# A change to a kernel

A Trainium2 kernel in Tile. Each change is traced through the code before it is run; then its result is given, and at the end why.

## The inputs

From the reference program:

~~~python
D_MODEL = 2048
BATCH = 1
SEQ = 512
DEPTH = 1
D_MIX = D_MODEL
D_CONV = D_MIX // 2
CONV_WIDTH = 3
N_HEADS = 8
HEAD_DIM = 128
D_ATTN = N_HEADS * HEAD_DIM
N_KV_HEADS = 2
GQA_GROUP = N_HEADS // N_KV_HEADS
D_KV = N_KV_HEADS * HEAD_DIM
N_BRANCH = 3
CMP_LEN = 32
CMP_STRIDE = 16
CMP_HIDDEN = 256
SLC_LEN = 64
N_SLC = 16
WINDOW = 512
Q_BLOCK = 128
ROPE_THETA = 10000.0
D_FF = 4 * D_MODEL
EPS = 1e-6
FORCE_BONUS = 1e4
D_IN = 3 * D_CONV + D_ATTN + 2 * N_BRANCH * D_KV + N_BRANCH * N_HEADS
kernel_name = "hybrid_shortconv_nsa_adaln_block"
_drawn_inputs = setup_inputs
def setup_inputs(seed: int = 0) -> dict:
    key = jax.random.key(seed)
    ks = jax.random.split(key, 24)
    f32 = jnp.float32
    def nrm(k, shape, s):
        return jax.random.normal(k, shape, f32) * s
    L = DEPTH
    return {
        "x": nrm(ks[0], (BATCH, SEQ, D_MODEL), 1.0),
        "c": nrm(ks[1], (BATCH, D_MODEL), 1.0),
        "w_ada": nrm(ks[2], (L, D_MODEL, 6 * D_MODEL), 0.5 * D_MODEL ** -0.5),
        "b_ada": nrm(ks[3], (L, 6 * D_MODEL), 0.02),
        "norm1_g": 1.0 + nrm(ks[4], (L, D_MODEL), 0.02),
        "w_in": nrm(ks[5], (L, D_MODEL, D_IN), D_MODEL ** -0.5),
        "conv_w": nrm(ks[6], (L, CONV_WIDTH, D_CONV), CONV_WIDTH ** -0.5),
        "conv_b": nrm(ks[7], (L, D_CONV), 0.02),
        "cmp_pe_k": nrm(ks[8], (L, CMP_LEN, HEAD_DIM), 0.1),
        "cmp_pe_v": nrm(ks[9], (L, CMP_LEN, HEAD_DIM), 0.1),
        "cmp_w1_k": nrm(ks[10], (L, CMP_LEN * HEAD_DIM, CMP_HIDDEN), (CMP_LEN * HEAD_DIM) ** -0.5),
        "cmp_w2_k": nrm(ks[11], (L, CMP_HIDDEN, HEAD_DIM), CMP_HIDDEN ** -0.5),
        "cmp_w1_v": nrm(ks[12], (L, CMP_LEN * HEAD_DIM, CMP_HIDDEN), (CMP_LEN * HEAD_DIM) ** -0.5),
        "cmp_w2_v": nrm(ks[13], (L, CMP_HIDDEN, HEAD_DIM), CMP_HIDDEN ** -0.5),
        "gnorm_conv_g": 1.0 + nrm(ks[14], (L, D_CONV), 0.02),
        "gnorm_attn_g": 1.0 + nrm(ks[15], (L, D_ATTN), 0.02),
        "w_out": nrm(ks[16], (L, D_MIX, D_MODEL), D_MIX ** -0.5),
        "norm2_g": 1.0 + nrm(ks[17], (L, D_MODEL), 0.02),
        "w_ff1": nrm(ks[18], (L, D_MODEL, D_FF), D_MODEL ** -0.5),
        "w_ff2": nrm(ks[19], (L, D_FF, D_MODEL), D_FF ** -0.5),
        "normf_g": 1.0 + nrm(ks[20], (D_MODEL,), 0.02),
    }
def setup_inputs(seed=0):
    import zlib
    import numpy as np
    out = dict(_drawn_inputs(seed))
    spreads = {}
    factors = {'norm1_g': 7.133,
     'conv_b': 191.53,
     'cmp_pe_k': 8.0,
     'cmp_pe_v': 13.234,
     'gnorm_conv_g': 112.316,
     'gnorm_attn_g': 109.901,
     'norm2_g': 18.091,
     'normf_g': 24.011}
    for name, (base, spread) in spreads.items():
        noise = np.random.default_rng([zlib.crc32(name.encode()), seed]).standard_normal(out[name].shape)
        drawn = base * np.exp(spread * noise) if base else spread * noise
        out[name] = __import__('jax').numpy.asarray(drawn.astype(out[name].dtype))
    for name, factor in factors.items():
        out[name] = (out[name] * factor).astype(out[name].dtype)
    return out
~~~

## The kernel

This version passes the check below. Parts that the changes do not touch are left out, as marked.

~~~python
import math
from contextlib import ExitStack
import concourse.bass as bass
import concourse.tile as tile
from concourse import mybir
from concourse._compat import with_exitstack
F32 = mybir.dt.float32
F32R = mybir.dt.float32r
BF16 = mybir.dt.bfloat16
AF = mybir.ActivationFunctionType
OP = mybir.AluOpType
AX = mybir.AxisListType
P = 128
T = 512
D = 2048
NK = D // P
HD = 128
NG = 2
NR = 4
NQ = T // P
NCMP = (T - 32) // 16 + 1
EPS = 1e-6
NEG = -1e30
SCALE = HD ** -0.5
BLOB = 1072
SLOT = 1032
NMAIN = 29
NSIDE = 7
PACE_B1 = [1, 1, 1, 2, 1, 1, 1, 2]
PACE_A2 = [1, 1, 1, 2, 1, 0, 0, 0]
PACE_B2 = [1, 1, 1, 1, 1, 1, 1, 1]
V_BADA, V_N1, V_CW, V_CB, V_GC, V_GA, V_N2, V_NF, V_END = 0, 96, 112, 136, 144, 152, 160, 176, 192
C_COS, C_SIN, C_ID, C_MASK, C_CMASK, C_ROW, C_END = 0, 512, 1024, 1152, 1280, 1408, 1409
M_SH1, M_SC1, M_G1, M_SH2, M_SC2, M_G2 = range(6)
@with_exitstack
def hybrid_layer(ctx: ExitStack, tc: tile.TileContext, a, out):
    nc = tc.nc
    PSUM = bass.MemoryType.PSUM
    consts = ctx.enter_context(tc.tile_pool(name="consts", bufs=1))
    small = ctx.enter_context(tc.tile_pool(name="small", bufs=4))
    mainp = ctx.enter_context(tc.tile_pool(name="mainp", bufs=NMAIN))
    dram = ctx.enter_context(tc.tile_pool(name="dram", bufs=1, space=bass.MemoryType.DRAM))
    front = ExitStack()
    attc = front.enter_context(tc.tile_pool(name="attc", bufs=1))
    stage = front.enter_context(tc.tile_pool(name="stage", bufs=2))
    def slot(dtype=F32, name="m"):
        return mainp.tile([P, SLOT], dtype, name=name, tag="m")
    def pair(dtype=F32, name="m"):
        return slot(dtype, name)[:, :2 * T].rearrange("p (a b) -> p a b", a=2)
    def temp(shape=(P, T), dtype=F32, name="t"):
        return small.tile(list(shape), dtype, name=name, tag="t", bufs=5)
    def accum(name="sacc"):
        return small.tile([P, T], F32, name=name, tag="acc2k", bufs=2)
    def load(src, cols=1024):
        raw = stage.tile([P, BLOB], F32, name="raw", bufs=3)
        nc.sync.dma_start(out=raw[:, :cols], in_=src)
        return raw
    def weights(src, cols=1024, spare=False):
        raw = load(src, cols)
        if spare:
            wh, wl = slot(F32R, name="swh"), slot(F32R, name="swl")
        else:
            wh = stage.tile([P, BLOB], F32R, name="wh")
            wl = stage.tile([P, BLOB], F32R, name="wl")
        nc.scalar.activation(wh[:, :cols], raw[:, :cols], AF.Copy)
        nc.vector.tensor_tensor(out=wl[:, :cols], in0=raw[:, :cols], in1=wh[:, :cols].bitcast(F32),
                                op=OP.subtract)
        return wh, wl
    def split(dst, src):
        nc.scalar.activation(dst[:, 0], src, AF.Copy)
        nc.vector.tensor_tensor(out=dst[:, 1], in0=src, in1=dst[:, 0].bitcast(F32), op=OP.subtract)
    def mm3(ps, lh, ll, rh, rl, start, stop, more=False):
        nc.tensor.matmul(ps, lh, rh, start=start, stop=False, skip_group_check=more)
        nc.tensor.matmul(ps, lh, rl, start=False, stop=False, skip_group_check=more)
        nc.tensor.matmul(ps, ll, rh, start=False, stop=stop, skip_group_check=more)
    cs = [pair(name="cs") for _ in range(2)]
    for i in range(2):
        src = a["c"][:, i * 1024:(i + 1) * 1024]
        nc.sync.dma_start(out=cs[i].rearrange("p a b -> p (a b)"),
                          in_=bass.AP(tensor=src.tensor, offset=src.offset, ap=[[0, P], [1, 1024]]))
    vec = consts.tile([P, V_END], F32, name="vec")
    nc.sync.dma_start(out=vec, in_=a["vec"][:, :V_END])
    xs = []
    for i in range(NK // 2):
        x2 = pair(name="x2")
        nc.sync.dma_start(out=x2, in_=a["xt"][i])
        xs.append(x2)
    ident = consts.tile([P, P], F32, name="ident")
    nc.sync.dma_start(out=ident, in_=a["cst"][:, C_ID:C_MASK])
    cst = attc.tile([P, C_END - C_MASK], F32, name="cst")
    nc.sync.dma_start(out=cst, in_=a["cst"][:, C_MASK:])
    cmask = cst[:, C_CMASK - C_MASK:C_ROW - C_MASK].rearrange("p (b n) -> p b n", b=NQ)
    rowv = cst[:, C_ROW - C_MASK:]
    ident_r = attc.tile([P, P], F32R, name="ident_r")
    mask_r = attc.tile([P, P], F32R, name="mask_r")
    rot = pair(name="rot")
    cos, sin = rot[:, 0], rot[:, 1]
    ones = consts.tile([P, P], F32, name="ones")
    nc.vector.memset(ones, 1.0)
    eps = consts.tile([P, 1], F32, name="eps")
    nc.vector.memset(eps, EPS)
    mod = consts.tile([P, 96], F32, name="mod")
    aff = consts.tile([P, 2 * NK], F32, name="aff")
    for i in range(2):
        th = pair(name="th")
        nc.scalar.activation(th, cs[i], AF.Tanh, scale=0.5)
        nc.vector.tensor_scalar(th, th, 1.0, 0.5, op0=OP.add, op1=OP.mult)
        nc.vector.tensor_tensor(out=cs[i], in0=cs[i], in1=th, op=OP.mult)
    nc.scalar.activation(small.tile([P, 1], F32, name="junk"), eps, AF.Sqrt)
    def ada(n, early=False):
        acc = small.tile([P, 2], F32, name="acc")
        for i in range(2):
            if early:
                w = slot(name="wa")[:, :1024]
                nc.sync.dma_start(out=w, in_=a["w_ada"][2 * n + i])
            else:
                w = load(a["w_ada"][2 * n + i])[:, :1024]
            scr = temp([P, 1024], BF16, name="scr")
            nc.vector.scalar_tensor_tensor(out=scr, in0=w, scalar=1.0,
                                           in1=cs[i].rearrange("p a b -> p (a b)"),
                                           op0=OP.mult, op1=OP.mult, accum_out=acc[:, i:i + 1])
        nc.vector.scalar_tensor_tensor(out=mod[:, n:n + 1], in0=acc[:, 0:1], scalar=acc[:, 1:2],
                                       in1=vec[:, V_BADA + n:V_BADA + n + 1], op0=OP.add, op1=OP.add)
    def col(which, k):
        return mod[:, which * NK + k:which * NK + k + 1]
    def row_norm(bank, square, width, dst, t0=0, t1=NQ):
        total = bank()
        for t in range(t0, t1):
            nc.tensor.matmul(total[:, t:t + 1], square[:, t * P:(t + 1) * P], ones[:, 0:1],
                             start=True, stop=True)
        row_bcast(bank, total[:, t0:t1], width, dst[:, t0 * P:t1 * P])
    def row_bcast(bank, total, width, dst):
        n = total.shape[-1]
        rs = small.tile([P, NQ], F32, name="rs")[:, :n]
        nc.scalar.activation(rs, total, AF.Sqrt, scale=1.0 / width, bias=eps)
        nc.vector.reciprocal(rs, rs)
        dg = temp([P, NQ, P], name="dg")[:, :n]
        nc.vector.tensor_tensor(out=dg, in0=ident[:, None, :].to_broadcast([P, n, P]),
                                in1=rs[:, :, None].to_broadcast([P, n, P]), op=OP.mult)
        ps = bank()
        nc.tensor.matmul(ps[:, :n * P], ones, dg.rearrange("p a b -> p (a b)"), start=True, stop=True)
        nc.scalar.activation(dst, ps[:, :n * P], AF.Copy)
    def modulated(dst, x, k, which, sh):
        t = temp(name="tmod")[:, :x.shape[-1]]
        nc.scalar.activation(t, x, AF.Identity, scale=aff[:, which * NK + k:which * NK + k + 1],
                             bias=col(sh, k))
        split(dst, t)
    def scale_col(which, k, sc, g):
        nc.vector.scalar_tensor_tensor(out=aff[:, which * NK + k:which * NK + k + 1], in0=col(sc, k),
                                       scalar=1.0, in1=vec[:, g + k:g + k + 1], op0=OP.add, op1=OP.mult)
    proj = ExitStack()
    side = proj.enter_context(tc.tile_pool(name="side", bufs=NSIDE, reuse_waits="tile"))
    psp = proj.enter_context(tc.tile_pool(name="psp", bufs=8, space=PSUM))
    def bank():
        return psp.tile([P, T], F32, name="ps")
    for i in range(NK // 2):
        sq = pair(name="sq2")
        nc.scalar.activation(sq, xs[i], AF.Square)
        if i == 0:
            sx = sq
        else:
            nc.vector.tensor_tensor(out=sx, in0=sx, in1=sq, op=OP.add)
    nc.vector.tensor_tensor(out=sx[:, 0], in0=sx[:, 0], in1=sx[:, 1], op=OP.add)
    rb = accum("rb")
    row_norm(bank, sx[:, 0], D, rb)
    def outer(ps, k, src, first, last, per=8, cut=0):
        wh, wl = weights(src)
        for n in range(per):
            s = slice((cut * per + n) * P, (cut * per + n + 1) * P)
            mm3(ps[n], wh[:, s], wl[:, s], hs[k][:, 0], hs[k][:, 1], first, last)
    hs = []
    part = {}
    todo = [w * NK + k for k in range(8, NK) for w in (M_SC1, M_SH1)]
    todo += [M_G1 * NK + k for k in range(NK)] + [w * NK + k for k in range(NK) for w in (M_SC2, M_SH2)] \
        + [M_G2 * NK + k for k in range(NK)]
    def more_ada(n, early=True):
        for _ in range(min(n, len(todo))):
            ada(todo.pop(0), early)
    for half in range(2):
        for grp in range(2):
            ps = [bank() for _ in range(8)]
            for k in range(8 * half, 8 * half + 8):
                if grp == 0:
                    x = xs[k // 2][:, k % 2]
                    nc.vector.tensor_tensor(out=x, in0=x, in1=rb, op=OP.mult)
                    if half == 0:
                        ada(M_SC1 * NK + k, True)
                        ada(M_SH1 * NK + k, True)
                    else:
                        more_ada(PACE_A2[k - 8], True)
                    scale_col(0, k, M_SC1, V_N1)
                    h = side.tile([P, 2, T], F32R, name="h") if k < NSIDE else pair(F32R, name="h_m")
                    modulated(h, x, k, 0, M_SH1)
                    hs.append(h)
                else:
                    more_ada((PACE_B1 if half == 0 else PACE_B2)[k % 8], True)
                outer(ps, k, a["w_kv"][k] if grp == 0 else a["w_cv"][k], k % 8 == 0, k % 8 == 7)
            for n in range(8):
                if half == 0:
                    if n % 2 == 0:
                        pp = pair(name="part")
                    part[grp, n] = pp[:, n % 2]
                    nc.scalar.activation(part[grp, n], ps[n], AF.Copy)
                else:
                    nc.vector.tensor_tensor(out=part[grp, n], in0=ps[n], in1=part[grp, n], op=OP.add)
        if half == 0:
            nc.scalar.activation(ident_r, ident, AF.Copy)
            nc.scalar.activation(mask_r, cst[:, :C_CMASK - C_MASK], AF.Copy)
            nc.sync.dma_start(out=rot, in_=a["cst"][:, C_COS:C_ID].rearrange("p (a b) -> p a b", a=2))
    def rope(dst, ps):
        t = pair(name="rt")
        nc.vector.tensor_tensor(out=t[:, 0], in0=ps, in1=cos, op=OP.mult)
        nc.vector.tensor_tensor(out=t[0:64, 1], in0=ps[64:128], in1=sin[64:128], op=OP.mult)
        nc.vector.tensor_tensor(out=t[64:128, 1], in0=ps[0:64], in1=sin[0:64], op=OP.mult)
        nc.vector.tensor_tensor(out=dst, in0=t[:, 0], in1=t[:, 1], op=OP.add)
    def rope_split(dst, ps, scale):
        t = temp(name="rs2")
        rope(t, ps)
        nc.scalar.activation(dst[:, 0], t, AF.Copy, scale=scale)
        nc.vector.scalar_tensor_tensor(out=dst[:, 1], in0=t, scalar=scale, in1=dst[:, 0].bitcast(F32),
                                       op0=OP.mult, op1=OP.subtract)
    kc = pair(name="kc")
    vc = [part[0, 2], part[0, 3]]
    for g in range(NG):
        rope(kc[:, g], part[0, g])
    kwin = [pair(F32R, name="kwin") for _ in range(NG)]
    kslc = [attc.tile([P, 2, 32 + T], F32R, name=f"kslc{g}") for g in range(NG)]
    for g in range(NG):
        rope_split(kslc[g][:, :, 32:], part[0, 4 + g], 1.0)
        rope_split(kwin[g], part[0, 6 + g], 1.0)
    background = []
    def tick():
        if background:
            try:
                next(background[0])
            except StopIteration:
                background.pop(0)
    def project(src, tiles):
        ps = bank()
        for half in range(2):
            wh, wl = weights(src(half))
            for j in range(8):
                k = half * 8 + j
                s = slice(j * P, (j + 1) * P)
                mm3(ps, wh[:, s], wl[:, s], tiles[k][:, 0], tiles[k][:, 1], k == 0, k == NK - 1)
            tick()
            more_ada(1)
        return ps
    vcmp = attc.tile([P, NG, 2, P], F32R, name="vcmp")
    cw2 = pair(name="cw2").rearrange("p a b -> p (a b)")[:, :576]
    nc.sync.dma_start(out=cw2, in_=a["vec"][:, V_END:])
    def compress(which, src):
        pe = cw2[:, which * 32:which * 32 + 32]
        w2 = [cw2[:, 64 + (which * 2 + i) * P:64 + (which * 2 + i + 1) * P] for i in range(2)]
# ... lines 255 to 288 left out
        nc.scalar.activation(tt, tt, AF.Tanh, scale=math.sqrt(2.0 / math.pi))
# ... lines 290 to 334 left out
        nc.scalar.activation(z, v, AF.Identity, scale=cw[2], bias=vec[:, V_CB + j:V_CB + j + 1])
# ... lines 336 to 350 left out
    gates = attc.tile([P, NQ, NG, NR, 3], F32, name="gates")
# ... lines 352 to 376 left out
    def head(n):
        q = pair(F32R, name="q")
        rope_split(q, raws[n], SCALE)
        qs.append(q)
    def mixed(j):
        y = ys[j // 2][:, j % 2]
        nc.vector.scalar_tensor_tensor(out=y, in0=y, scalar=vec[:, V_GC + j:V_GC + j + 1], in1=rc,
                                       op0=OP.mult, op1=OP.mult)
        m = pair(F32R, name="mix")
        split(m, y)
        mix.append(m)
    def between():
        for n in range(NR):
            head(n)
            yield
        for j in range(8):
            mixed(j)
            if j % 2:
                yield
# ... lines 396 to 419 left out
    pa = att.enter_context(tc.tile_pool(name="pa", bufs=8, reuse_waits="tile"))
    psw = att.enter_context(tc.tile_pool(name="psw", bufs=2, space=PSUM, reuse_waits="tile"))
    pss = att.enter_context(tc.tile_pool(name="pss", bufs=3, space=PSUM, reuse_waits="tile"))
    pst = att.enter_context(tc.tile_pool(name="pst", bufs=2, space=PSUM, reuse_waits="tile"))
    psv = att.enter_context(tc.tile_pool(name="psv", bufs=1, space=PSUM, reuse_waits="tile"))
    ssq = attc.tile([P, NG, NQ], F32, name="ssq")
    x1 = []
    def out_conv(m):
        if m % 2 == 0:
            x1.append(pair(name="x1"))
            out_conv.x = load(a["xt"][m // 2].rearrange("p a b -> p (a b)"))
        ps = psw.tile([P, T], F32, name="pw")
        wh, wl = weights(a["w_oc"][m])
        for k in range(8):
            s = slice(k * P, (k + 1) * P)
            mm3(ps, wh[:, s], wl[:, s], mix[k][:, 0], mix[k][:, 1], k == 0, k == 7)
        nc.vector.scalar_tensor_tensor(out=x1[m // 2][:, m % 2], in0=ps, scalar=col(M_G1, m),
                                       in1=out_conv.x[:, (m % 2) * T:(m % 2 + 1) * T],
                                       op0=OP.mult, op1=OP.add)
    def attention(g, qb):
        L = (qb + 1) * P
        qc = slice(qb * P, (qb + 1) * P)
        probs = {}
        pcx = attc.tile([P, NR + 3, 32], F32, name="pc", bufs=2)
# ... lines 444 to 446 left out
        for b in (1, 2):
# ... lines 448 to 451 left out
            nm = small.tile([P, NR], F32, name="nm")
            sm = small.tile([P, NR], F32, name="sm")
            cf = small.tile([P, NR], F32, name="cf")
            for r in range(NR):
                q = qs[g * NR + r]
                s = pss.tile([P, T], F32, name="s")
# ... lines 458 to 463 left out
                p = pa.tile([P, T], F32, name="p")
# ... lines 465 to 474 left out
        if L == T:
            s = pss.tile([P, T], F32, name="s")
# ... lines 477 to 482 left out
        nm = small.tile([P, NR], F32, name="nm")
        sm = small.tile([P, NR], F32, name="sm")
        cf = small.tile([P, NR], F32, name="cf")
# ... lines 486 to 496 left out
        pv = psv.tile([P, T], F32, name="pv")
        for b in (1, 2):
            for kb in range(qb + 1):
                pt = pst.tile([P, T], F32, name="pt")
                for r in range(NR):
                    nc.tensor.transpose(pt[:, r * P:(r + 1) * P], probs[b, r][:, kb * P:(kb + 1) * P], ident)
                tt = pa.tile([P, 2, T], F32R, name="tt", bufs=3)
# ... lines 504 to 506 left out
            if b == 1:
                pt = pst.tile([P, T], F32, name="pt")
# ... lines 509 to 511 left out
                tt = pa.tile([P, 2, T], F32R, name="tt", bufs=3)
                split(tt, pt)
                mm3(pv, vcmp[:, g, 0], vcmp[:, g, 1], tt[:, 0], tt[:, 1], False, False)
        sq = temp(name="sq")
# ... lines 516 to 518 left out
        sr = attc.tile([P, P], F32, name="sr")
        nc.vector.tensor_reduce(out=sr, in_=sq.rearrange("p (r t) -> p t r", r=NR), axis=AX.X, op=OP.add)
        st = pst.tile([P, T], F32, name="pt")
# ... lines 522 to 539 left out
    tot = small.tile([P, NQ], F32, name="tot")
    nc.vector.tensor_tensor(out=tot, in0=ssq[:, 0], in1=ssq[:, 1], op=OP.add)
    ra = accum("rc")
    row_bcast(lambda: pst.tile([P, T], F32, name="pt"), tot, 1024, ra)
# ... lines 544 to 557 left out
    ffp = ffn.enter_context(tc.tile_pool(name="ffp", bufs=2, reuse_waits="tile"))
    psf = ffn.enter_context(tc.tile_pool(name="psf", bufs=8, space=PSUM, reuse_waits="tile"))
    HT = T // 2
    LO, HI = slice(0, HT), slice(HT, T)
    halves = (LO, HI)
    whole = slice(0, T)
    def bankf():
        return psf.tile([P, T], F32, name="pf")
    def raw_blob(src):
        raw = ffp.tile([P, 1024], F32, name="rw", bufs=6)
        nc.sync.dma_start(out=raw, in_=src)
        return raw
    def hl_tile():
        t = ffp.tile([P, 2, 1024], F32R, name="hl", bufs=3)
        return t[:, 0], t[:, 1]
    def hilo(dst, src):
        nc.scalar.activation(dst[0], src, AF.Copy)
        nc.vector.tensor_tensor(out=dst[1], in0=src, in1=dst[0].bitcast(F32), op=OP.subtract)
        return dst
    def square_into(sacc, xm, c, first):
        if first:
            nc.scalar.activation(sacc[:, c], xm, AF.Square)
        else:
            sq = temp(name="sq")[:, c]
            nc.scalar.activation(sq, xm, AF.Square)
            nc.vector.tensor_tensor(out=sacc[:, c], in0=sacc[:, c], in1=sq, op=OP.add)
    def residual(ps, m, c):
        xm = x1[m // 2][:, m % 2, c]
        nc.vector.scalar_tensor_tensor(out=xm, in0=ps[:, c], scalar=col(M_G1, m), in1=xm,
                                       op0=OP.mult, op1=OP.add)
        square_into(sacc, xm, c, m == 0)
    x1d = [dram.tile([P, 2, T], F32, name=f"x1d{i}") for i in range(NK // 2)]
# ... lines 590 to 592 left out
        wh, wl = hilo(hl_tile(), raw_blob(a["w_oa"][k]))
# ... lines 594 to 601 left out
    for i in range(8):
        if i < 3:
            dst = hl_tile()
        elif i == 3:
            dst = [ffp.tile([P, 1024], F32R, name="sg", bufs=2) for _ in range(2)]
        elif i == 4:
            dst = [ffp.tile([P, 2, 2, HT], F32R, name="gt", bufs=3).rearrange("p a b c -> p (a b c)")
# ... lines 609 to 613 left out
    def late_out(hf):
        c = halves[hf]
        for i in range(8):
            wh, wl = kept[i]
            for k in range(8):
                s = slice(k * P, (k + 1) * P)
                mm3(pm[i][:, c], wh[:, s], wl[:, s], mixa[k][:, 0, c], mixa[k][:, 1, c], k == 0, k == 7)
            residual(pm[i], 8 + i, c)
            if i % 2:
                j = 4 + i // 2
                nc.gpsimd.dma_start(out=x1d[j][:, :, c], in_=x1[j][:, :, c])
# ... lines 625 to 627 left out
    def tslot():
        return slot(F32R, name="tk")[:, :4 * HT].rearrange("p (k h t) -> p k h t", k=2, h=2)
    def tsplit(dst, src):
        nc.scalar.activation(dst[:, :, 0], src, AF.Copy)
        nc.vector.tensor_tensor(out=dst[:, :, 1], in0=src, in1=dst[:, :, 0].bitcast(F32), op=OP.subtract)
    def sub(dst, x, y, op=OP.subtract):
        nc.vector.tensor_tensor(out=dst, in0=x, in1=y, op=op)
    def normed(kp, hf):
        c = halves[hf]
        x = x1[kp]
        t = temp((P, 2, HT), name="xr")
        nc.vector.tensor_tensor(out=t, in0=x[:, :, c], in1=r2[:, None, c].to_broadcast([P, 2, HT]),
                                op=OP.mult)
        for u in range(2):
            k = 2 * kp + u
            nc.scalar.activation(x[:, u, c], t[:, u], AF.Identity, scale=aff[:, NK + k:NK + k + 1],
                                 bias=col(M_SH2, k))
    def low_tokens():
        row_norm(bankf, sacc, D, r2, 0, 2)
        for kp in range(8):
            normed(kp, 0)
            for u, i in ((0, B1), (1, B2)):
                if kp % 2 == 0:
                    tok[i][kp // 2] = tslot()
                split(tok[i][kp // 2][:, kp % 2], x1[kp][:, u, LO])
# ... lines 653 to 672 left out
    def operands(raw, only=None):
        a11, a21, a22, a12 = raw
        s1, s2 = [ffp.tile([P, 1024], F32, name="sg", bufs=2) for _ in range(2)]
# ... lines 676 to 692 left out
        yield hilo(hl_tile(), a22)
    def run(ps, w, toks, first, last, base=0, n=8):
        wh, wl = w
        for k in range(n):
            s = slice((base + k) * P, (base + k + 1) * P)
            t = toks[k // 2][:, k % 2]
            mm3(ps[:, :HT], wh[:, s], wl[:, s], t[:, 0], t[:, 1], first and k == 0, last and k == n - 1, True)
    CHAIN = {B1: ("a", True, False), U6: ("b", True, False), T5: ("c", True, False),
             B2: ("a", False, True), T7: ("b", False, False), B3: ("c", False, True),
             T4: ("b", False, True)}
    gd = [[[dram.tile([P, 2, 2, HT], F32R, name=f"g{f}_{i}_{j}") for j in range(2)] for i in range(7)]
          for f in range(8)]
    g12d = [dram.tile([P, 2, 2, HT], F32R, name=f"g7_{j}") for j in range(2)]
    pre = {}
    def snapshot(p):
        p1 = ffp.tile([P, HT], F32, name="p1", bufs=3)
        nc.scalar.activation(p1, pre[p][0][:, :HT], AF.Copy)
        pre[p].append(p1)
    def ahead(p, i):
        w = hilo(hl_tile(), raw_blob(a["w_f1"][p, 0 if i == B1 else 3]))
        if i == B1:
            pre[p] = [bankf()]
        run(pre[p][0], w, tok[i], i == B1, True)
        if i == B1:
            snapshot(p)
    def ff1(p):
        early = p in pre
        raw = [raw_blob(a["w_f1"][p, b]) for b in range(4)]
        ps = {}
# ... lines 722 to 757 left out
        for src, idx in ((x, (B1, B2)), (z, (T5, T7)), (v, (U6, T4))):
            g = ffp.tile([P, 2, 2, HT], F32R, name="gt", bufs=3)
# ... lines 760 to 762 left out
        for j, dst in enumerate((gd[p // 4][B3], g12d) if p >= 28 else (gd[p // 4][B3],)):
            g = ffp.tile([P, 2, HT], F32R, name="gb", bufs=1)
# ... lines 765 to 782 left out
    ngate = consts.tile([P, NK], F32, name="ngate")
# ... lines 784 to 787 left out
    base = []
    def update(m, c, src, neg=False):
        xm = x1[m // 2][:, m % 2, c]
        gate = ngate[:, m:m + 1] if neg else col(M_G2, m)
        nc.vector.scalar_tensor_tensor(out=xm, in0=src, scalar=gate, in1=xm, op0=OP.mult, op1=OP.add)
    def final(m, c):
        xm = x1[m // 2][:, m % 2, c]
        square_into(sacc, xm, c, m == (c == HI))
        nc.scalar.activation(xm, xm, AF.Copy, scale=vec[:, V_NF + m:V_NF + m + 1])
    def finish(hf):
        c = halves[hf]
        row_norm(bankf, sacc, D, rf, 2 * hf, 2 * hf + 2)
        for k in range(NK // 2):
            xk = x1[k][:, :, c]
            nc.vector.tensor_tensor(out=xk, in0=xk, in1=rf[:, None, c].to_broadcast([P, 2, HT]), op=OP.mult)
            nc.sync.dma_start(out=out[hf, k], in_=xk)
    def shared(mp):
        update(2 * mp, HI, base[mp])
        update(2 * mp + 1, HI, base[mp], True)
        update(2 * mp + 1, LO, base[mp], True)
    def residual_pairs():
        for k in range(len(x1), len(x1) + 2):
            x1.append(pair(name="x1"))
            nc.gpsimd.dma_start(out=x1[k], in_=x1d[k])
        if len(base) < len(x1):
            e = slot(name="base")
            base.extend(e[:, j * HT:(j + 1) * HT] for j in range(4))
    def plain(q):
# ... lines 816 to 820 left out
        for b in (0, 3, 1, 2):
            dst = hl_tile() if b != 2 else [ffp.tile([P, 1024], F32R, name="sg", bufs=2) for _ in range(2)]
# ... lines 823 to 833 left out
    for f in range(8):
# ... lines 835 to 840 left out
        last = f == 7
        for q in range(3 if last else 4):
# ... lines 843 to 846 left out
            for i, w in enumerate(operands(raw)):
                ch, first, end = CHAIN[i]
                for j in range(2):
# ... lines 850 to 855 left out
                    if i == B1:
                        if f == 0:
                            nc.scalar.activation(base[mp], b, AF.Copy)
                        else:
                            sub(base[mp], b, base[mp], OP.add)
                        if last:
                            shared(mp)
                    elif i == U6:
                        update(m, HI, b, True)
                    elif i == T5:
                        update(m + 1, HI, b, True)
                    elif i == B2:
                        update(m, LO, b)
                        if last:
                            final(m, LO)
                    elif i == T7:
                        update(m + 1, HI, b)
                        if last:
                            final(m + 1, HI)
                    elif i == B3:
                        update(m, HI, b)
                        if last:
                            final(m, HI)
                    else:
                        update(m + 1, LO, b)
                        if last:
                            final(m + 1, LO)
    plain(3)
    ffn.close()
def _shape_constants(np):
    half = HD // 2
    inv = np.float32(10000.0) ** (-np.arange(0, HD, 2, dtype=np.float32) / np.float32(HD))
    ang = np.arange(T, dtype=np.float32)[None, :] * inv[:, None].astype(np.float32)
    cos, sin = np.cos(ang).astype(np.float32), np.sin(ang).astype(np.float32)
    cst = np.zeros((P, C_END), np.float32)
    cst[:half, C_COS:C_COS + T] = cst[half:, C_COS:C_COS + T] = cos
    cst[:half, C_SIN:C_SIN + T] = sin
    cst[half:, C_SIN:C_SIN + T] = -sin
    cst[:, C_ID:C_ID + P] = np.eye(P)
    i = np.arange(P)
    cst[:, C_MASK:C_MASK + P] = np.where(i[None, :] <= i[:, None], 0.0, NEG)
    n = np.arange(32)
    for b in range(NQ):
        ok = (16 * n[None, :] + 31 <= b * P + i[:, None]) & (n[None, :] < NCMP)
        cst[:, C_CMASK + b * 32:C_CMASK + (b + 1) * 32] = np.where(ok, 0.0, NEG)
    cst[:, C_ROW] = i >= 31
    return cst
def _layouts(np, x, c, w_ada, b_ada, norm1_g, w_in, conv_w, conv_b, cmp_pe_k, cmp_pe_v, cmp_w1_k,
             cmp_w2_k, cmp_w1_v, cmp_w2_v, gnorm_conv_g, gnorm_attn_g, w_out, norm2_g, w_ff1, w_ff2,
             normf_g):
    def tiles(w):
        k, n = w.shape
        h = k // 1024
        return w.reshape(h, 8, P, n // P, P).transpose(3, 0, 2, 1, 4).reshape(h * n // P, P, 1024)
    def cols(v):
        return v.reshape(-1, P).T
    def quads(w):
        w = w.reshape(-1, 2, 2, P, 1024)
        return np.stack([w[:, 0, 0], w[:, 1, 0], w[:, 1, 1], w[:, 0, 1]], axis=1)
    w_in = w_in[0]
    d = {"cst": _shape_constants(np)}
    d["c"] = c
    d["xt"] = x[0].T.reshape(NK // 2, 2, P, T).transpose(0, 2, 1, 3)
    d["w_ada"] = w_ada[0].T.reshape(96, P, 2, 1024).transpose(0, 2, 1, 3).reshape(192, P, 1024)
    d["vec"] = np.concatenate(
        [cols(b_ada), cols(norm1_g), cols(conv_w), cols(conv_b), cols(gnorm_conv_g), cols(gnorm_attn_g),
         cols(norm2_g), cols(normf_g), cmp_pe_k[0].T, cmp_pe_v[0].T, cmp_w2_k[0][:P], cmp_w2_k[0][P:],
         cmp_w2_v[0][:P], cmp_w2_v[0][P:]], axis=1)
    d["w_kv"] = np.concatenate([w_in[:, 4096:4864], w_in[:, 5120:5376]], axis=1).reshape(NK, P, 1024)
    conv = w_in[:, :3072].reshape(D, 3, 8, P)[:, [1, 2, 0]].transpose(0, 2, 1, 3).reshape(D, 3072)
    d["w_cv"] = conv[:, :1024].reshape(NK, P, 1024)
    d["w_conv"] = tiles(conv[:, 1024:])
    d["w_q"] = w_in[:, 3072:4096].reshape(8, 2, P, 2, 512).transpose(3, 0, 2, 1, 4).reshape(16, P, 1024)
    wv = [np.concatenate([w_in[:, 4864 + P * g:4864 + P * g + P], w_in[:, 5376 + P * g:5376 + P * g + P],
                          w_in[:, 5632 + 12 * g:5632 + 12 * g + 12]], axis=1)
          .reshape(4, 4, P, 268).transpose(0, 2, 1, 3).reshape(4, P, BLOB) for g in range(NG)]
    d["w_v"] = np.concatenate(wv)
    d["cmp_w1"] = np.concatenate([w[0].reshape(8, 4, P, 256).transpose(0, 2, 1, 3).reshape(8, P, 1024)
                                  for w in (cmp_w1_k, cmp_w1_v)])
    d["w_oc"] = tiles(w_out[0][:1024])
    d["w_oa"] = w_out[0][1024:, :1024].reshape(8, P, 1024)
    d["w_oa2"] = tiles(w_out[0][1024:, 1024:])
    d["w_f1"] = quads(w_ff1[0].reshape(8, 2, P, 32, 2, P).transpose(3, 4, 1, 2, 0, 5))
    d["w_f2"] = quads(w_ff2[0].reshape(8, 4, 2, P, 4, 2, 2, P).transpose(0, 4, 6, 2, 3, 5, 1, 7))
    return d
OUT_SHAPE = (2, NK // 2, P, 2, T // 2)
def unpack(out):
    return out.transpose(0, 4, 1, 3, 2).reshape(1, T, D)
def kernel(**inputs):
    import numpy as np
    import concourse.bacc as bacc
    from concourse.bass_utils import run_bass_kernel_spmd
    lay = _layouts(np, **{k: np.asarray(v) for k, v in inputs.items()})
    arrays = {f"in_{k}": np.ascontiguousarray(v) for k, v in lay.items()}
    nc = bacc.Bacc("TRN2", target_bir_lowering=False, num_devices=1)
    args = {k[3:]: nc.dram_tensor(k, v.shape, mybir.dt.from_np(v.dtype), kind="ExternalInput").ap()
            for k, v in arrays.items()}
    out = nc.dram_tensor("out", OUT_SHAPE, F32, kind="ExternalOutput").ap()
# ... lines 954 to 958 left out
~~~

## The check

Each version is built for the chip and then run in the instruction-level simulator with its race detector on. The run must end, and the outputs must be finite and agree with the reference within bounds. A version can fail by a data race, a semaphore race, a deadlock, NaN or inf, wrong values, a read of memory that it has not written, or a refusal by the build. The simulator fills memory that was never written with NaN and refuses most reads of bytes that still belong to an earlier tile. Tile gives a tile its slot at its first write; tiles of one tag take their slots in the order in which the code first writes them, while other ready work may be reordered; a deadlock over slots is found when the kernel is built. The race detector takes semaphore waits and drains, with what follows from them, as order. Queue order serves between TensorE's matmuls and transposes, except in the row-tile case below; on another engine it does not order a compute instruction's write after an earlier compute instruction's read, whatever the distance. It also counts as data races, when nothing orders them, two engines on one PSUM bank and 32-partition quadrant, reads included; two matmuls from different row tiles of one tiling mode into one bank and quadrant; and two Pool instructions in which different Q7 cores both read or both write the same 16 partitions, the cores being counted from each operand's start partition. A wait on an engine's compute instruction covers its earlier compute instructions. Most reads of SBUF or PSUM bytes last written under another tensor's name are refused, padding included.

## Change 1, to the kernel above

~~~diff
--- before.py
+++ after.py
@@ -26,11 +26,10 @@
 SLOT = 1032
 NMAIN = 29
 NSIDE = 7
-PACE_B1 = [1, 1, 1, 2, 1, 1, 1, 2]
-PACE_A2 = [1, 1, 1, 2, 1, 0, 0, 0]
-PACE_B2 = [1, 1, 1, 1, 1, 1, 1, 1]
-V_BADA, V_N1, V_CW, V_CB, V_GC, V_GA, V_N2, V_NF, V_END = 0, 96, 112, 136, 144, 152, 160, 176, 192
-C_COS, C_SIN, C_ID, C_MASK, C_CMASK, C_ROW, C_END = 0, 512, 1024, 1152, 1280, 1408, 1409
+NWA = 8
+V_BADA, V_N1, V_CW, V_CB, V_GC, V_GA, V_N2, V_NF, V_C, V_ID, V_END = \
+    0, 96, 112, 136, 144, 152, 160, 176, 192, 208, 336
+C_COS, C_SIN, C_MASK, C_CMASK, C_ROW, C_END = 0, 512, 1024, 1152, 1280, 1281
 M_SH1, M_SC1, M_G1, M_SH2, M_SC2, M_G2 = range(6)
 @with_exitstack
 def hybrid_layer(ctx: ExitStack, tc: tile.TileContext, a, out):
@@ -51,9 +50,12 @@
         return small.tile(list(shape), dtype, name=name, tag="t", bufs=5)
     def accum(name="sacc"):
         return small.tile([P, T], F32, name=name, tag="acc2k", bufs=2)
+    pinned = [False]
+    def pin(ins):
+        return tc.keep_in_program_order(ins) if pinned[0] else ins
     def load(src, cols=1024):
         raw = stage.tile([P, BLOB], F32, name="raw", bufs=3)
-        nc.sync.dma_start(out=raw[:, :cols], in_=src)
+        pin(nc.sync.dma_start(out=raw[:, :cols], in_=src))
         return raw
     def weights(src, cols=1024, spare=False):
         raw = load(src, cols)
@@ -62,33 +64,27 @@
         else:
             wh = stage.tile([P, BLOB], F32R, name="wh")
             wl = stage.tile([P, BLOB], F32R, name="wl")
-        nc.scalar.activation(wh[:, :cols], raw[:, :cols], AF.Copy)
-        nc.vector.tensor_tensor(out=wl[:, :cols], in0=raw[:, :cols], in1=wh[:, :cols].bitcast(F32),
-                                op=OP.subtract)
+        pin(nc.scalar.activation(wh[:, :cols], raw[:, :cols], AF.Copy))
+        pin(nc.vector.tensor_tensor(out=wl[:, :cols], in0=raw[:, :cols], in1=wh[:, :cols].bitcast(F32),
+                                    op=OP.subtract))
         return wh, wl
     def split(dst, src):
-        nc.scalar.activation(dst[:, 0], src, AF.Copy)
-        nc.vector.tensor_tensor(out=dst[:, 1], in0=src, in1=dst[:, 0].bitcast(F32), op=OP.subtract)
+        pin(nc.scalar.activation(dst[:, 0], src, AF.Copy))
+        pin(nc.vector.tensor_tensor(out=dst[:, 1], in0=src, in1=dst[:, 0].bitcast(F32), op=OP.subtract))
     def mm3(ps, lh, ll, rh, rl, start, stop, more=False):
-        nc.tensor.matmul(ps, lh, rh, start=start, stop=False, skip_group_check=more)
-        nc.tensor.matmul(ps, lh, rl, start=False, stop=False, skip_group_check=more)
-        nc.tensor.matmul(ps, ll, rh, start=False, stop=stop, skip_group_check=more)
-    cs = [pair(name="cs") for _ in range(2)]
-    for i in range(2):
-        src = a["c"][:, i * 1024:(i + 1) * 1024]
-        nc.sync.dma_start(out=cs[i].rearrange("p a b -> p (a b)"),
-                          in_=bass.AP(tensor=src.tensor, offset=src.offset, ap=[[0, P], [1, 1024]]))
+        pin(nc.tensor.matmul(ps, lh, rh, start=start, stop=False, skip_group_check=more))
+        pin(nc.tensor.matmul(ps, lh, rl, start=False, stop=False, skip_group_check=more))
+        pin(nc.tensor.matmul(ps, ll, rh, start=False, stop=stop, skip_group_check=more))
+    pinned[0] = True
     vec = consts.tile([P, V_END], F32, name="vec")
-    nc.sync.dma_start(out=vec, in_=a["vec"][:, :V_END])
+    pin(nc.sync.dma_start(out=vec, in_=a["vec"][:, :V_END]))
+    ident = vec[:, V_ID:V_END]
     xs = []
     for i in range(NK // 2):
         x2 = pair(name="x2")
-        nc.sync.dma_start(out=x2, in_=a["xt"][i])
+        pin(nc.sync.dma_start(out=x2, in_=a["xt"][i]))
         xs.append(x2)
-    ident = consts.tile([P, P], F32, name="ident")
-    nc.sync.dma_start(out=ident, in_=a["cst"][:, C_ID:C_MASK])
     cst = attc.tile([P, C_END - C_MASK], F32, name="cst")
-    nc.sync.dma_start(out=cst, in_=a["cst"][:, C_MASK:])
     cmask = cst[:, C_CMASK - C_MASK:C_ROW - C_MASK].rearrange("p (b n) -> p b n", b=NQ)
     rowv = cst[:, C_ROW - C_MASK:]
     ident_r = attc.tile([P, P], F32R, name="ident_r")
@@ -96,17 +92,27 @@
     rot = pair(name="rot")
     cos, sin = rot[:, 0], rot[:, 1]
     ones = consts.tile([P, P], F32, name="ones")
-    nc.vector.memset(ones, 1.0)
+    pin(nc.vector.memset(ones, 1.0))
     eps = consts.tile([P, 1], F32, name="eps")
-    nc.vector.memset(eps, EPS)
+    pin(nc.vector.memset(eps, EPS))
     mod = consts.tile([P, 96], F32, name="mod")
     aff = consts.tile([P, 2 * NK], F32, name="aff")
-    for i in range(2):
-        th = pair(name="th")
-        nc.scalar.activation(th, cs[i], AF.Tanh, scale=0.5)
-        nc.vector.tensor_scalar(th, th, 1.0, 0.5, op0=OP.add, op1=OP.mult)
-        nc.vector.tensor_tensor(out=cs[i], in0=cs[i], in1=th, op=OP.mult)
-    nc.scalar.activation(small.tile([P, 1], F32, name="junk"), eps, AF.Sqrt)
+    cs = [pair(name="cs") for _ in range(2)]
+    sc = small.tile([P, NK], F32, name="sc")
+    pin(nc.scalar.activation(sc, vec[:, V_C:V_ID], AF.Tanh, scale=0.5))
+    pin(nc.vector.tensor_scalar(sc, sc, 1.0, 0.5, op0=OP.add, op1=OP.mult))
+    pin(nc.vector.tensor_tensor(out=sc, in0=sc, in1=vec[:, V_C:V_ID], op=OP.mult))
+    pin(nc.scalar.activation(small.tile([P, 1], F32, name="junk"), eps, AF.Sqrt))
+    ring = [slot(name="wa")[:, :1024] for _ in range(NWA)]
+    turn = [0]
+    def dot(w, i, acc):
+        scr = temp([P, 1024], BF16, name="scr")
+        pin(nc.vector.scalar_tensor_tensor(out=scr, in0=w, scalar=1.0,
+                                           in1=cs[i].rearrange("p a b -> p (a b)"),
+                                           op0=OP.mult, op1=OP.mult, accum_out=acc[:, i:i + 1]))
+    def bias_in(n, acc):
+        pin(nc.vector.scalar_tensor_tensor(out=mod[:, n:n + 1], in0=acc[:, 0:1], scalar=acc[:, 1:2],
+                                           in1=vec[:, V_BADA + n:V_BADA + n + 1], op0=OP.add, op1=OP.add))
     def ada(n, early=False):
         acc = small.tile([P, 2], F32, name="acc")
         for i in range(2):
@@ -115,12 +121,18 @@
                 nc.sync.dma_start(out=w, in_=a["w_ada"][2 * n + i])
             else:
                 w = load(a["w_ada"][2 * n + i])[:, :1024]
-            scr = temp([P, 1024], BF16, name="scr")
-            nc.vector.scalar_tensor_tensor(out=scr, in0=w, scalar=1.0,
-                                           in1=cs[i].rearrange("p a b -> p (a b)"),
-                                           op0=OP.mult, op1=OP.mult, accum_out=acc[:, i:i + 1])
-        nc.vector.scalar_tensor_tensor(out=mod[:, n:n + 1], in0=acc[:, 0:1], scalar=acc[:, 1:2],
-                                       in1=vec[:, V_BADA + n:V_BADA + n + 1], op0=OP.add, op1=OP.add)
+            dot(w, i, acc)
+        bias_in(n, acc)
+    def ada_steps(n):
+        acc = small.tile([P, 2], F32, name="acc")
+        for i in range(2):
+            w = ring[turn[0] % NWA]
+            turn[0] += 1
+            pin(nc.sync.dma_start(out=w, in_=a["w_ada"][2 * n + i]))
+            dot(w, i, acc)
+            if i:
+                bias_in(n, acc)
+            yield 1.25
     def col(which, k):
         return mod[:, which * NK + k:which * NK + k + 1]
     def row_norm(bank, square, width, dst, t0=0, t1=NQ):
@@ -132,81 +144,168 @@
     def row_bcast(bank, total, width, dst):
         n = total.shape[-1]
         rs = small.tile([P, NQ], F32, name="rs")[:, :n]
-        nc.scalar.activation(rs, total, AF.Sqrt, scale=1.0 / width, bias=eps)
-        nc.vector.reciprocal(rs, rs)
+        pin(nc.scalar.activation(rs, total, AF.Sqrt, scale=1.0 / width, bias=eps))
+        pin(nc.vector.reciprocal(rs, rs))
+        ps = spread(bank, rs)
+        if dst is not None:
+            nc.scalar.activation(dst, ps[:, :n * P], AF.Copy)
+        return ps
+    def spread(bank, v):
+        n = v.shape[-1]
         dg = temp([P, NQ, P], name="dg")[:, :n]
-        nc.vector.tensor_tensor(out=dg, in0=ident[:, None, :].to_broadcast([P, n, P]),
-                                in1=rs[:, :, None].to_broadcast([P, n, P]), op=OP.mult)
+        pin(nc.vector.tensor_tensor(out=dg, in0=ident[:, None, :].to_broadcast([P, n, P]),
+                                    in1=v[:, :, None].to_broadcast([P, n, P]), op=OP.mult))
         ps = bank()
-        nc.tensor.matmul(ps[:, :n * P], ones, dg.rearrange("p a b -> p (a b)"), start=True, stop=True)
-        nc.scalar.activation(dst, ps[:, :n * P], AF.Copy)
-    def modulated(dst, x, k, which, sh):
+        pin(nc.tensor.matmul(ps[:, :n * P], ones, dg.rearrange("p a b -> p (a b)"), start=True, stop=True))
+        return ps
+    def modulate(x, k, which, sh):
         t = temp(name="tmod")[:, :x.shape[-1]]
-        nc.scalar.activation(t, x, AF.Identity, scale=aff[:, which * NK + k:which * NK + k + 1],
-                             bias=col(sh, k))
-        split(dst, t)
+        pin(nc.scalar.activation(t, x, AF.Identity, scale=aff[:, which * NK + k:which * NK + k + 1],
+                                 bias=col(sh, k)))
+        return t
     def scale_col(which, k, sc, g):
-        nc.vector.scalar_tensor_tensor(out=aff[:, which * NK + k:which * NK + k + 1], in0=col(sc, k),
-                                       scalar=1.0, in1=vec[:, g + k:g + k + 1], op0=OP.add, op1=OP.mult)
+        pin(nc.vector.scalar_tensor_tensor(out=aff[:, which * NK + k:which * NK + k + 1], in0=col(sc, k),
+                                           scalar=1.0, in1=vec[:, g + k:g + k + 1], op0=OP.add, op1=OP.mult))
     proj = ExitStack()
     side = proj.enter_context(tc.tile_pool(name="side", bufs=NSIDE, reuse_waits="tile"))
     psp = proj.enter_context(tc.tile_pool(name="psp", bufs=8, space=PSUM))
     def bank():
         return psp.tile([P, T], F32, name="ps")
+    spreads = [spread(bank, sc[:, 4 * i:4 * i + 4]) for i in range(4)]
+    total = [bank() for _ in range(2)]
+    sx = None
+    def sums(v, i):
+        for t in range(NQ):
+            pin(nc.tensor.matmul(total[i][:, t:t + 1], v[:, t * P:(t + 1) * P], ones[:, 0:1],
+                                 start=True, stop=True))
     for i in range(NK // 2):
         sq = pair(name="sq2")
-        nc.scalar.activation(sq, xs[i], AF.Square)
+        pin(nc.scalar.activation(sq, xs[i], AF.Square))
         if i == 0:
             sx = sq
+        elif i < 6:
+            pin(nc.vector.tensor_tensor(out=sx, in0=sx, in1=sq, op=OP.add))
+            if i == 5:
+                pin(nc.vector.tensor_tensor(out=sx[:, 0], in0=sx[:, 0], in1=sx[:, 1], op=OP.add))
+                sums(sx[:, 0], 0)
+        elif i == 6:
+            s7 = sq
+            pin(nc.vector.tensor_tensor(out=s7[:, 0], in0=s7[:, 0], in1=s7[:, 1], op=OP.add))
         else:
-            nc.vector.tensor_tensor(out=sx, in0=sx, in1=sq, op=OP.add)
-    nc.vector.tensor_tensor(out=sx[:, 0], in0=sx[:, 0], in1=sx[:, 1], op=OP.add)
-    rb = accum("rb")
-    row_norm(bank, sx[:, 0], D, rb)
-    def outer(ps, k, src, first, last, per=8, cut=0):
-        wh, wl = weights(src)
-        for n in range(per):
-            s = slice((cut * per + n) * P, (cut * per + n + 1) * P)
-            mm3(ps[n], wh[:, s], wl[:, s], hs[k][:, 0], hs[k][:, 1], first, last)
+            for j in range(2):
+                pin(nc.vector.tensor_tensor(out=s7[:, 0], in0=s7[:, 0], in1=sq[:, j], op=OP.add))
+            sums(s7[:, 0], 1)
+    tot = small.tile([P, NQ], F32, name="tot")
+    pin(nc.vector.tensor_copy(tot, total[0][:, :NQ]))
+    for i in range(4):
+        pin(nc.scalar.activation(cs[i // 2][:, i % 2], spreads[i], AF.Copy))
     hs = []
     part = {}
-    todo = [w * NK + k for k in range(8, NK) for w in (M_SC1, M_SH1)]
-    todo += [M_G1 * NK + k for k in range(NK)] + [w * NK + k for k in range(NK) for w in (M_SC2, M_SH2)] \
+    todo = [M_G1 * NK + k for k in range(NK)] + [w * NK + k for k in range(NK) for w in (M_SC2, M_SH2)] \
         + [M_G2 * NK + k for k in range(NK)]
+    done = [0]
+    rb = accum("rb")
+    def tokens(k, r):
+        x = xs[k // 2][:, k % 2]
+        pin(nc.vector.tensor_tensor(out=x, in0=x, in1=r, op=OP.mult))
+        h = side.tile([P, 2, T], F32R, name="h") if k < NSIDE else pair(F32R, name="h_m")
+        t = modulate(x, k, 0, M_SH1)
+        pin(nc.scalar.activation(h[:, 0], t, AF.Copy))
+        return h, t
+    def low(h, t):
+        pin(nc.vector.tensor_tensor(out=h[:, 1], in0=t, in1=h[:, 0].bitcast(F32), op=OP.subtract))
+        hs.append(h)
+    def work():
+        late = None
+        for k in range(1, NK):
+            for w in (M_SC1, M_SH1):
+                for n, cost in enumerate(ada_steps(w * NK + k)):
+                    yield cost
+                    if late is not None and n == 0:
+                        low(*late)
+                        late = None
+                        yield 0.7
+                if w == M_SC1:
+                    scale_col(0, k, M_SC1, V_N1)
+            late = tokens(k, rb)
+            yield 0.9
+        low(*late)
+        yield 0.7
+        while todo:
+            yield from ada_steps(todo.pop(0))
+    steps = [("w_kv", k) for k in range(4)] + [("w_cv", k) for k in range(8)] \
+        + [("w_kv", k) for k in range(4, NK)] + [("w_cv", k) for k in range(8, NK)]
+    def blob(s):
+        return weights(a[steps[s][0]][steps[s][1]])
+    for c in ada_steps(M_SC1 * NK):
+        pass
+    scale_col(0, 0, M_SC1, V_N1)
+    pin(nc.vector.tensor_tensor(out=tot, in0=tot, in1=total[1][:, :NQ], op=OP.add))
+    rs = row_bcast(bank, tot, D, None)
+    for c in ada_steps(M_SH1 * NK):
+        pass
+    raw0 = load(a["w_kv"][0])
+    wh0 = stage.tile([P, BLOB], F32R, name="wh")
+    wl0 = stage.tile([P, BLOB], F32R, name="wl")
+    pin(nc.scalar.activation(wh0[:, :1024], raw0[:, :1024], AF.Copy))
+    ht = tokens(0, rs)
+    pin(nc.vector.tensor_tensor(out=wl0[:, :1024], in0=raw0[:, :1024], in1=wh0[:, :1024].bitcast(F32),
+                                op=OP.subtract))
+    low(*ht)
+    pin(nc.scalar.activation(rb, rs, AF.Copy))
+    flow = work()
+    clock, ready = 0.0, 0.0
+    w = (wh0, wl0)
+    banks = {}
+    for s, (name, k) in enumerate(steps):
+        grp = 0 if name == "w_kv" else 1
+        first = k == 0 or (k, grp) in ((4, 0), (8, 1))
+        last = k == NK - 1 or (k, grp) in ((3, 0), (7, 1))
+        if first:
+            ps = [bank() for _ in range(8)]
+        wh, wl = w
+        for n in range(8):
+            c = slice(n * P, (n + 1) * P)
+            mm3(ps[n], wh[:, c], wl[:, c], hs[k][:, 0], hs[k][:, 1], first, last)
+        ready = max(ready, clock) if s < 4 else ready
+        ready += 5.6
+        if s + 1 < len(steps):
+            nxt = steps[s + 1][1]
+            if s >= 4:
+                w = blob(s + 1)
+                clock += 1.2
+            while len(hs) <= nxt:
+                clock += next(flow)
+            if s < 4:
+                w = blob(s + 1)
+                clock += 1.2
+        if last:
+            for n in range(8):
+                if k < 8:
+                    if n % 2 == 0:
+                        pp = pair(name="part")
+                    part[grp, n] = pp[:, n % 2]
+                    pin(nc.scalar.activation(part[grp, n], ps[n], AF.Copy))
+                else:
+                    pin(nc.vector.tensor_tensor(out=part[grp, n], in0=ps[n], in1=part[grp, n], op=OP.add))
+                    clock += 0.7
+        while clock < ready - 1.0:
+            cost = next(flow, None)
+            if cost is None:
+                break
+            clock += cost
+        if s == 14:
+            pin(nc.sync.dma_start(out=cst, in_=a["cst"][:, C_MASK:]))
+            pin(nc.sync.dma_start(out=rot, in_=a["cst"][:, C_COS:C_MASK].rearrange("p (a b) -> p a b", a=2)))
+            pin(nc.scalar.activation(ident_r, ident, AF.Copy))
+        if s == 18:
+            pin(nc.scalar.activation(mask_r, cst[:, :C_CMASK - C_MASK], AF.Copy))
+    while turn[0] % 2:
+        next(flow)
+    pinned[0] = False
     def more_ada(n, early=True):
         for _ in range(min(n, len(todo))):
             ada(todo.pop(0), early)
-    for half in range(2):
-        for grp in range(2):
-            ps = [bank() for _ in range(8)]
-            for k in range(8 * half, 8 * half + 8):
-                if grp == 0:
-                    x = xs[k // 2][:, k % 2]
-                    nc.vector.tensor_tensor(out=x, in0=x, in1=rb, op=OP.mult)
-                    if half == 0:
-                        ada(M_SC1 * NK + k, True)
-                        ada(M_SH1 * NK + k, True)
-                    else:
-                        more_ada(PACE_A2[k - 8], True)
-                    scale_col(0, k, M_SC1, V_N1)
-                    h = side.tile([P, 2, T], F32R, name="h") if k < NSIDE else pair(F32R, name="h_m")
-                    modulated(h, x, k, 0, M_SH1)
-                    hs.append(h)
-                else:
-                    more_ada((PACE_B1 if half == 0 else PACE_B2)[k % 8], True)
-                outer(ps, k, a["w_kv"][k] if grp == 0 else a["w_cv"][k], k % 8 == 0, k % 8 == 7)
-            for n in range(8):
-                if half == 0:
-                    if n % 2 == 0:
-                        pp = pair(name="part")
-                    part[grp, n] = pp[:, n % 2]
-                    nc.scalar.activation(part[grp, n], ps[n], AF.Copy)
-                else:
-                    nc.vector.tensor_tensor(out=part[grp, n], in0=ps[n], in1=part[grp, n], op=OP.add)
-        if half == 0:
-            nc.scalar.activation(ident_r, ident, AF.Copy)
-            nc.scalar.activation(mask_r, cst[:, :C_CMASK - C_MASK], AF.Copy)
-            nc.sync.dma_start(out=rot, in_=a["cst"][:, C_COS:C_ID].rearrange("p (a b) -> p a b", a=2))
     def rope(dst, ps):
         t = pair(name="rt")
         nc.vector.tensor_tensor(out=t[:, 0], in0=ps, in1=cos, op=OP.mult)
@@ -891,7 +990,6 @@
     cst[:half, C_COS:C_COS + T] = cst[half:, C_COS:C_COS + T] = cos
     cst[:half, C_SIN:C_SIN + T] = sin
     cst[half:, C_SIN:C_SIN + T] = -sin
-    cst[:, C_ID:C_ID + P] = np.eye(P)
     i = np.arange(P)
     cst[:, C_MASK:C_MASK + P] = np.where(i[None, :] <= i[:, None], 0.0, NEG)
     n = np.arange(32)
@@ -914,12 +1012,11 @@
         return np.stack([w[:, 0, 0], w[:, 1, 0], w[:, 1, 1], w[:, 0, 1]], axis=1)
     w_in = w_in[0]
     d = {"cst": _shape_constants(np)}
-    d["c"] = c
     d["xt"] = x[0].T.reshape(NK // 2, 2, P, T).transpose(0, 2, 1, 3)
     d["w_ada"] = w_ada[0].T.reshape(96, P, 2, 1024).transpose(0, 2, 1, 3).reshape(192, P, 1024)
     d["vec"] = np.concatenate(
         [cols(b_ada), cols(norm1_g), cols(conv_w), cols(conv_b), cols(gnorm_conv_g), cols(gnorm_attn_g),
-         cols(norm2_g), cols(normf_g), cmp_pe_k[0].T, cmp_pe_v[0].T, cmp_w2_k[0][:P], cmp_w2_k[0][P:],
+         cols(norm2_g), cols(normf_g), c[0].reshape(NK, P).T, np.eye(P, dtype=np.float32), cmp_pe_k[0].T, cmp_pe_v[0].T, cmp_w2_k[0][:P], cmp_w2_k[0][P:],
          cmp_w2_v[0][:P], cmp_w2_v[0][P:]], axis=1)
     d["w_kv"] = np.concatenate([w_in[:, 4096:4864], w_in[:, 5120:5376]], axis=1).reshape(NK, P, 1024)
     conv = w_in[:, :3072].reshape(D, 3, 8, P)[:, [1, 2, 0]].transpose(0, 2, 1, 3).reshape(D, 3072)
~~~

### Trace

**Step 1, the hunks.**
- Constants: pace lists and `C_ID` go; `NWA=8`; `V_C=192`, `V_ID=208`, `V_END=336`; the `cst` offsets shift by 128.
- `pin` wraps instructions in `tc.keep_in_program_order` while `pinned[0]` holds.
- `ident` becomes a view of `vec`. The `c` broadcast DMA goes; `cs` is rebuilt from `sc` (new tag in `small`) through four PSUM banks.
- `ring`: eight long-lived "m" slots for `w_ada`; `dot`, `bias_in`, `ada_steps`.
- `row_bcast` is split with `spread`; `modulated` becomes `modulate`.
- The norm sum goes into two banks, `total[0]` and `total[1]`.
- The projection loop is reordered by `steps` and `flow`; `outer` is removed.
- Host: `vec` gains `c` and an identity; `cst` loses its identity.

**Step 2, layout.** `cols` gives 96+16+24+8+8+8+16+16 = 192. Then `c[0].reshape(NK, P).T` fills 192..207 and `np.eye` 208..335. The DMA takes `[:, :V_END]` = 336 columns. Later `cw2` reads from `V_END`: 32+32+4*128 = 576, which matches `[:, :576]`. For `cst`, 1281-1024 = 257 columns, the same as before. `rot` takes 0..1023, cos then sin. All agree.

**Step 3, is `cs` the same value?** `dg[p,a,j] = ident[p,j]*sc[p,4i+a]`; `ones.T @ dg` gives `sc[j,4i+a]` on every partition at column a*128+j, which is silu of c[(4i+a)*128+j]. The copy puts spread i at `cs[i // 2][:, i % 2]`, that is 512 columns from 512i. The `sc` arithmetic, (tanh(c/2)+1)*0.5*c, is the old one. `ones` is set by memset before the first spread. The value is right.

**Step 4, the norm.** `sx` gathers pairs 0 to 5, folds its halves, then `sums(..., 0)`. `s7` is pair 6 folded, then both halves of pair 7, then `sums(..., 1)`. `tot = total[0][:, :NQ]` plus `total[1][:, :NQ]` covers all 16 blocks. Each of the four column matmuls has `start=True`: the Trainium skill (PSUM page) says this clears bits, not data, and nothing accumulates afterwards, so the earlier columns stay. Only columns 0..3 are read, all written. Each DVE instruction has one PSUM input at most.

**Step 5, PSUM slots.** Four spreads, two totals and `rs` make seven banks of eight. The first eight-bank group begins after every reader of those has been emitted: `cs` copies, `tot` copy and add, `tokens(0, rs)`, and `rb` from `rs`. Could ACT and DVE collide on `rs`? Both touch one bank, and Tile serialises same-bank accesses of two engines within a tensor. The later group of eight at s=4 follows the copies emitted at s=3; at s=12 it follows those of s=11; at s=24, the adds of s=23. No cycle.

**Step 6, does each accumulation group close?** kv: k 0..3, start at k=0, stop at (3,0); then 4..15. cv: 0..7 and 8..15. At (3,0) and (7,1) `k < 8` copies into `part`; at k=15 it adds. All 16 blocks are counted once. `stop` and `start` follow `last` and `first`. (7,0) is not `last`, and (8,0) is not `first`. Correct.

**Step 7, is `hs[k]` present when used?** The loop `while len(hs) <= nxt` runs before the next step's matmuls. First trip s=0: nxt=1, `hs` has one entry. The flow runs SC1 and SH1 of k=1, tokens, then one step of k=2, then `low`: 5+0.9+1.25+0.7 = 7.85. At s=3 nxt=0, nothing is required. In the middle, s=15: the clock is near 96, blobs took about 19, leaving 77 for flow, about k=11, against the required nxt=8. The final k appends its `low` after the loop. Each `aff` column is written by `scale_col` before `tokens`, and `col(M_SH1,k)` by the second `ada_steps`. No early read.

**Step 8, "m" slots.** The ring's eight stay live for the whole section. Also live: `cs` 2, `part` 8 once s=11 is past, `rot` 1, and `h_m` for k=7..15, 9, since `hs` serves the later projections. That is 28. With `xs[7]` still held at k=15 it is 29, exactly `NMAIN`. Is `xs[7]` released in any case? Its last read, in `modulate`, precedes the write of `h[:, 0]`. Early on: 8 `xs`, a few `sq2`, 2 `cs`, 8 ring fit. At k=8: 4 `xs`, 2 `h_m`, at most 19 others, 25. `side` gets exactly seven tiles. No slot deadlock.

**Step 9, ring reuse and small tags.** The DMA into `ring[0]` for the ninth use overwrites bytes that an earlier `dot` reads; it is one tile with a tracked write after read, and Tile gives the DMA its wait on that DVE instruction. All queues are pinned in the code's order, in which each wait points backwards, so no cycle forms. The "t" tag has five: a held `t` of `late`, plus one `scr` at a time; `low` comes after one `dot`. `acc` has four buffers and at most one open.

**Step 10, end of the flow.** If a generator stopped after i=0, `turn[0]` is odd, and one `next(flow)` does i=1 and `bias_in`. So no `mod` column is popped but unfinished. Do enough columns finish? Final clock is about 186; k work takes about 99, blobs 37, adds 11, leaving about 38, or some 15 columns. 64-15 = 49 remain, against 80-24 = 56 before. The later consumers had capacity for 56, and the order G1, SC2/SH2, G2 is kept. `mod` is complete.

**Step 11, space.** `consts` grows 576-512 = 64 bytes; `sc` adds 4*64 = 256; net 320. Visible in the ffn phase: `mainp` 29*4128 = 119712; `consts` 1344+512+32+384+128+64 = 2464; `small` 10240+4096+896+256 = 15488; `ffp` 24576+24576+8192+12288+2048+3072 = 74752. Sum 212416 against about 212,800, about 400 spare. Visible in the projection phase: 119712+2464+15488+30016+28672 = 196352, plus `attc` about 15552 = 211904, about 900 spare. Tags in left-out lines would come on top, so the total cannot be formed. This stays a risk of refusal, not a shown fault.

**Step 12, removed names.** `outer`, `modulated` and `C_ID` have no remaining printed use. Left-out lines could call them; not guessed at. `more_ada` is defined before `project`. `ident` is used by later transposes, as fp32 from `vec` in `consts`, which stays open.

**Step 13, weighing.** No printed line gives a race, an unwritten read or a wrong value. The riskiest new access is the repeated DMA into `ring`, closed by one tile's tracked dependency on `dot` in pinned order, with the slot count just meeting 29. The remaining risk is the 320 bytes of growth near the SBUF limit. The forecast is a pass, with a build refusal as the main alternative.

Verdict before the run: it passes the check (chance of passing: 75 in 100).

### Result

The version passed the check. It also gave the right result on a Trainium2 chip.

## Why change 1 passed

A near version read memory that it had not written, or went out of bounds:

~~~text
RuntimeError: Attempt to read data for sbuf tensor mod_98 (id: 21) accessed memory that's uninitialized
~~~

From that version to this one:

~~~diff
--- before.py
+++ after.py
@@ -173,10 +173,10 @@
         return psp.tile([P, T], F32, name="ps")
     spreads = [spread(bank, sc[:, 4 * i:4 * i + 4]) for i in range(4)]
-    total = bank()
+    total = [bank() for _ in range(2)]
     sx = None
-    def sums(v, first):
+    def sums(v, i):
         for t in range(NQ):
-            pin(nc.tensor.matmul(total[:, t:t + 1], v[:, t * P:(t + 1) * P], ones[:, 0:1],
-                                 start=first, stop=not first, skip_group_check=True))
+            pin(nc.tensor.matmul(total[i][:, t:t + 1], v[:, t * P:(t + 1) * P], ones[:, 0:1],
+                                 start=True, stop=True))
     for i in range(NK // 2):
         sq = pair(name="sq2")
@@ -188,5 +188,5 @@
             if i == 5:
                 pin(nc.vector.tensor_tensor(out=sx[:, 0], in0=sx[:, 0], in1=sx[:, 1], op=OP.add))
-                sums(sx[:, 0], True)
+                sums(sx[:, 0], 0)
         elif i == 6:
             s7 = sq
@@ -195,5 +195,7 @@
             for j in range(2):
                 pin(nc.vector.tensor_tensor(out=s7[:, 0], in0=s7[:, 0], in1=sq[:, j], op=OP.add))
-            sums(s7[:, 0], False)
+            sums(s7[:, 0], 1)
+    tot = small.tile([P, NQ], F32, name="tot")
+    pin(nc.vector.tensor_copy(tot, total[0][:, :NQ]))
     for i in range(4):
         pin(nc.scalar.activation(cs[i // 2][:, i % 2], spreads[i], AF.Copy))
@@ -239,5 +241,6 @@
         pass
     scale_col(0, 0, M_SC1, V_N1)
-    rs = row_bcast(bank, total[:, :NQ], D, None)
+    pin(nc.vector.tensor_tensor(out=tot, in0=tot, in1=total[1][:, :NQ], op=OP.add))
+    rs = row_bcast(bank, tot, D, None)
     for c in ada_steps(M_SH1 * NK):
         pass
@@ -298,4 +301,6 @@
         if s == 18:
             pin(nc.scalar.activation(mask_r, cst[:, :C_CMASK - C_MASK], AF.Copy))
+    while turn[0] % 2:
+        next(flow)
     pinned[0] = False
     def more_ada(n, early=True):
~~~

The weak place is the end of the step loop. `ada_steps` yields after each half column, and `work` has already taken that column from the list with `todo.pop(0)`. `while clock < ready - 1.0` can therefore stop between the halves. `bias_in` runs only `if i:`, and the later `more_ada` reads only what is left in `todo`, so nothing else would write that `mod` column.

By the code's own clock, before the copies or adds of s=31 the flow has made 31 half steps beyond the 15 k blocks. At s=30 the clock's fixed part is 99 + 36 + 1.2 + 5.6 = 141.8, the target is 180.45, and 38.65 / 1.25 rounds up to 31. The 5.6 of adds at s=31 then reaches 186.05 or more, so no step follows. `turn[0]` is 4 + 60 + 31 = 95, odd. The open column is the sixteenth of `todo`, the last `M_G1` one. `while turn[0] % 2: next(flow)` runs its second half and `bias_in`.

The near version lacks that loop, and its message, a read of uninitialized `mod_98`, fits: likely that column's `col(M_G1, m)` read, as the message names no instruction. The rule, that unwritten bytes may as a rule not be read, comes from the message; the skipped write comes from the code.

The trace in hindsight. Step 10 decided it: it names the odd `turn[0]`, the one `next(flow)` and the resulting `bias_in`. One number there is false: "64-15 = 49 remain". The loop finishes the sixteenth column, so 48 remain. The trace left the parity conditional although the printed costs fix it at 95. Step 10's claim that later consumers had capacity for 56 rests on partly left-out code. Step 13 ranks the `ring` overwrite as the riskiest access and omits the half-finished column that the near version shows failing. Step 11's open space doubt and step 12's doubt about left-out uses of removed names are settled by the pass.

To carry over. When work is moved into a generator that a cost clock may stop between yields, check that an item already popped from the work list is finished before another consumer takes over the list, and count the yields to see where it stops.
